# A change to a kernel

A Trainium2 kernel in Tile. Each change is traced through the code before it is run; then its result is given, and at the end why.

## The inputs

From the reference program:

~~~python
D_MODEL = 1024
BATCH = 1
SEQ = 1024
DEPTH = 2
DEC_BATCH = 8
DEC_SEQ = 8
PAST_LEN = 1024
PAGE_SIZE = 128
N_A_LAYERS = DEPTH // 2
N_B_LAYERS = DEPTH - N_A_LAYERS
EPS = 1e-6
A_HEADS = 8
A_DK = 128
A_DV = 128
CONV_W = 4
CHUNK = 64
A_QK_DIM = A_HEADS * A_DK
A_V_DIM = A_HEADS * A_DV
A_CONV_DIM = 2 * A_QK_DIM + A_V_DIM
A_PROJ_DIM = A_CONV_DIM + A_V_DIM + 2 * A_HEADS
B_GROUPS = ((128, 1), (512, 4), (2048, 16))
N_GROUPS = 3
B_HEADS = 16
B_DH = 64
B_KV_HEADS = 4
B_QPK = B_HEADS // B_KV_HEADS
B_BLOCK = 128
MAX_WINDOW = 2048
D_FF = -(-8 * D_MODEL // (3 * 256)) * 256
kernel_name = 'yoco_gated_deltanet_dilated_window_step'
_drawn_inputs = setup_inputs
def setup_inputs(seed: int = 0) -> dict:
    key = jax.random.key(seed)
    ks = jax.random.split(key, 20)
    f32 = jnp.float32
    win_buf = min(MAX_WINDOW, PAST_LEN)
    def nrm(k, shape, scale):
        return jax.random.normal(k, shape, f32) * scale
    dt = jnp.exp(jax.random.uniform(ks[11], (N_A_LAYERS, A_HEADS), f32, math.log(1e-3), math.log(1e-1)))
    return {
        'x_prompt': nrm(ks[0], (BATCH, SEQ, D_MODEL), 1.0),
        'x_sample': nrm(ks[1], (DEC_BATCH, DEC_SEQ, D_MODEL), 1.0),
        'state_conv': nrm(ks[2], (N_A_LAYERS, DEC_BATCH, CONV_W - 1, A_CONV_DIM), 1.0),
        'state_delta': nrm(ks[3], (N_A_LAYERS, DEC_BATCH, A_HEADS, A_DK, A_DV), 0.3),
        'cache_k': nrm(ks[4], (DEC_BATCH, win_buf, B_KV_HEADS, B_DH), 1.0),
        'cache_v': nrm(ks[5], (DEC_BATCH, win_buf, B_KV_HEADS, B_DH), 1.0),
        'norms': 1.0 + nrm(ks[6], (DEPTH, 4, D_MODEL), 0.05),
        'kv_norm': 1.0 + nrm(ks[7], (D_MODEL,), 0.05),
        'a_w_in': nrm(ks[8], (N_A_LAYERS, D_MODEL, A_PROJ_DIM), D_MODEL ** -0.5),
        'a_conv_w': nrm(ks[9], (N_A_LAYERS, CONV_W, A_CONV_DIM), CONV_W ** -0.5),
        'a_log': jnp.log(jax.random.uniform(ks[10], (N_A_LAYERS, A_HEADS), f32, 1.0, 16.0)),
        'a_dt_bias': dt + jnp.log(-jnp.expm1(-dt)),
        'a_o_gain': 1.0 + nrm(ks[12], (N_A_LAYERS, A_DV), 0.05),
        'a_w_out': nrm(ks[13], (N_A_LAYERS, A_V_DIM, D_MODEL), A_V_DIM ** -0.5),
        'b_w_kv': nrm(ks[14], (D_MODEL, 2 * B_KV_HEADS * B_DH), D_MODEL ** -0.5),
        'b_w_q': nrm(ks[15], (N_B_LAYERS, D_MODEL, N_GROUPS * B_HEADS * B_DH), D_MODEL ** -0.5),
        'b_w_o': nrm(ks[16], (N_B_LAYERS, B_HEADS * B_DH, D_MODEL), (B_HEADS * B_DH) ** -0.5),
        'ffn_w_in': nrm(ks[17], (DEPTH, D_MODEL, 2 * D_FF), D_MODEL ** -0.5),
        'ffn_w_out': nrm(ks[18], (DEPTH, D_FF, D_MODEL), D_FF ** -0.5),
    }
def setup_inputs(seed=0):
    import zlib
    import numpy as np
    out = dict(_drawn_inputs(seed))
    spreads = {}
    factors = {}
    for name, (base, spread) in spreads.items():
        noise = np.random.default_rng([zlib.crc32(name.encode()), seed]).standard_normal(out[name].shape)
        drawn = base * np.exp(spread * noise) if base else spread * noise
        out[name] = __import__('jax').numpy.asarray(drawn.astype(out[name].dtype))
    for name, factor in factors.items():
        out[name] = (out[name] * factor).astype(out[name].dtype)
    return out
~~~

## The kernel

This version passes the check below. Parts that the changes do not touch are left out, as marked.

~~~python
import math
import numpy as np
from contextlib import ExitStack, nullcontext
from functools import partial
from itertools import cycle, islice
import concourse.bass as bass
import concourse.tile as tile
from concourse import mybir
from concourse.masks import make_identity
from concourse._compat import with_exitstack
F32 = mybir.dt.float32
F32R = mybir.dt.float32r
# ... lines 13 to 18 left out
P = 128
D = 1024
KD = D // P
SP = 1024
DB, DL = 8, 8
SD = DB * DL
T = SP + SD
# ... lines 26 to 51 left out
def stream(*stages):
    live = [None] * len(stages)
    def push(item):
        live.insert(0, None if item is None else [item, None])
        live.pop()
        for s, x in zip(stages, live):
            if x is not None:
                x[1] = s(x[0], x[1])
            yield
    return push
class Net:
    def __init__(self, ctx, tc):
# ... lines 64 to 68 left out
        self.dram = ctx.enter_context(tc.tile_pool(name="dram", bufs=1, space=DRAM))
# ... lines 70 to 80 left out
    def weights(self, es, rb, wb, side=None):
        self.wpool = self.rpool = self.jpool = self.pool(es, "wpool", side)
        self.rb, self.wb = rb, wb
    def pool(self, es, name, side=None):
        return es.enter_context(self.tc.tile_pool(name=name, bufs=1, side=side, reuse_waits="tile"))
    def junk(self):
        return self.jpool.tile([P, D], BF16, tag="junk", name="junk", bufs=2)
    def bank(self, tag):
        return self.ps.tile([P, 512], F32, tag=f"b{next(self.tags[tag])}", name=tag)
# ... lines 90 to 124 left out
    def h_pool(self, es, side=None):
        self.hpool = es.enter_context(self.tc.tile_pool(name="hpool", bufs=1, side=side, reuse_waits="tile"))
# ... lines 127 to 160 left out
        self.nc.sync.dma_start(g, bass.AP(tensor=row.tensor, offset=row.offset, ap=[[0, P], [1, D]]))
# ... lines 162 to 209 left out
    def ffn_in(self, w_in, gd):
        nc, tc = self.nc, self.tc
        with ExitStack() as es:
            fa, fb = self.pool(es, "ffa"), self.pool(es, "ffb")
            def load(n):
                w = (fa, fb)[n % 2].tile([P, KD, 256], F32, name="w")
                c = n % 2 * FF + n // 2 * 256
                for j in (slice(0, 4), slice(4, 8)):
                    nc.sync.dma_start(w[:, j], w_in[j.start * P:j.stop * P, c:c + 256].rearrange("(k p) c -> p k c", p=P))
                return w
# ... lines 220 to 264 left out
            for blk in range(NF // 2):
                y = self.wide().rearrange("p (f x t) -> p f x t", f=2, x=2)
                for k in range(2):
                    n = 2 * blk + k
                    first = n == 0
# ... lines 270 to 285 left out
    def ffn_out(self, gd, w_out, grow_idx, xin, xout, after, last=2):
        nc, tc = self.nc, self.tc
        with ExitStack() as es:
# ... lines 289 to 295 left out
            for fs in blocks:
                gs, ws = [], []
                for f in fs:
# ... lines 299 to 308 left out
                    dec = [g[:, z:z + SD].rearrange("p (x t) -> p x t", x=2) for z in (SP, SP + SD)]
# ... lines 310 to 339 left out
    def mixer_weights(self, es, w_out):
        nc = self.nc
        w = []
        for nh in range(2):
            mp = self.pool(es, "mixw")
            w.append([mp.tile([P, KD, 512], F32R, name=f"mw{nh}_{x}") for x in ("hi", "lo")])
        def split():
            with self.tc.tile_pool(name="mixr", bufs=4, side="right", reuse_waits="tile") as rp:
# ... lines 348 to 356 left out
    def mixer_out(self, es, w, oT, grow_idx, xin, xout, after, late=False):
        nc = self.nc
        mp = es.enter_context(self.tc.tile_pool(name="mix", bufs=2, reuse_waits="tile"))
        grow = self.gain_rows(*grow_idx, mp)
        def load(tt):
            t0, p = tok(tt)
            o = mp.tile([P, KD, P], F32, name="o_in", bufs=1)
            s = mp.tile([P, KD, 2 * P], F32R, name="o_hl")
            for k in (slice(0, KD - 1), slice(KD - 1, KD)) if late and tt == PAIRS[0] else (slice(0, KD),):
                nc.sync.dma_start(o[:, k, :p], oT[k, :, t0:t0 + p].rearrange("k p t -> p k t"))
                nc.scalar.activation(s[:, k, :p], o[:, k, :p], AF.Copy)
                nc.vector.tensor_sub(s[:, k, p:2 * p], o[:, k, :p], s[:, k, :p])
            return s
# ... lines 370 to 410 left out
H = 8
# ... lines 412 to 416 left out
class Gdn:
    def gdn_masks(self, cp):
# ... lines 419 to 438 left out
        blocks(sel8, 8, DB, [])
# ... lines 440 to 452 left out
        U8 = new("U8", p=SD, shape=(2, DB, DL), val=1.0)
        for x in range(2):
            sel(U8[:, x], [[DL, DB], [1, DL]], 0, -1)
            sel(U8[:, x], [[-DL, DB], [0, DL]], 0, 1)
        D8 = new("D8", p=SD, shape=(32,))
        for r in range(0, SD, 32):
            nc.vector.tensor_mul(D8[r:r + 32], D0[r:r + 32], U8[r:r + 32, 0].rearrange("p b l -> p (b l)")[:, r:r + 32])
        L8 = new("L8", p=SD, shape=(DB, DL), val=1.0)
        sel(L8, [[-DL, DB], [-1, DL]], -1, 1)
        sel(L8, [[DL, DB], [0, DL]], DL - 1, -1)
        Q8 = new("Q8", shape=(DB, DB, DL), val=1.0)
        sel(Q8, [[-1, DB], [1, DB], [0, DL]], 0, 0, op=ALU.is_equal)
        return m
    def gdn(self, first, w_in, conv_w, a_log, dt_bias, o_gain, state_conv, state_delta, conv_p, conv_s, delta_p, delta_s,
            oT, tail, nheads=H):
        nc, tc = self.nc, self.tc
        qkv = self.dram.tile([H, 3, P, T], F32, name="qkv")
        on = self.dram.tile([H, P, T], F32, name="on")
        with ExitStack() as es:
            self.h_pool(es, side="right")
            hh = self.h_tiles()
            self.banks(mm=2, A=2, B=2, C=2)
            self.weights(es, 2, 2, side="right")
            cp = es.enter_context(tc.tile_pool(name="gdnc", bufs=1, side="right"))
            dp = es.enter_context(tc.tile_pool(name="gdnd", bufs=1, side="right"))
            ew = ExitStack()
            wk = ew.enter_context(tc.tile_pool(name="gdnw", bufs=1))
# ... lines 480 to 484 left out
            def room():
                tag = next(tags)
                return slot("room", tag, 1 if "T" in tag or tag == "N" else 2).rearrange("p a b -> p (a b)")
            first(hh, room, ("A", "B", "C"))
            cv, hist = self.gdn_conv_consts(cp, room, conv_w, state_conv)
            last = cp.tile([P, 24, 27], F32, name="last")
            m, st = {}, {}
            v = [{"hd": i, "state": state_delta[:, i].rearrange("b k v -> k b v")} for i in ORDER[:nheads]]
            def setup():
                m.update(self.gdn_masks(cp))
                st.update(self.gdn_stats(cp, dp, m, hh, w_in, a_log, dt_bias))
                yield 1.0
            def gates(step, room):
                return self.gdn_gates([g for g, j in GATES.items() if j == step and g < nheads], dp, hh, w_in, on, oT, v[-1], room)
            for i in range(nheads + 2):
                ts = []
                if i >= 2:
                    ts.append(self.gdn_scan(v[i - 2], wk, slot, m, st, og, qkv, delta_p, delta_s, on, oT))
                if 0 < i <= nheads:
                    ts.append(self.gdn_prep(v[i - 1], wk, slot, m, st, qkv))
                if i < nheads:
                    ts.append(self.gdn_dense(ORDER[i], dp, hh, w_in, cv, hist, last, qkv))
                if i == 0:
                    ts.append(setup())
                if i == nheads:
                    ts.append(self.gdn_conv_rows(dp, last, conv_p, conv_s))
                free = [slot("o", x).rearrange("p a b -> p (a b)")[:, :T] for x in ("N", "kT", "qT")] if i == nheads + 1 else []
                ts.append(gates(i, free))
                merge(*ts)
            ew.close()
            free = [dp.tile([P, XW], F32, tag=x, name="o")[:, :T] for x in ("xr", "yc")]
# ... lines 516 to 533 left out
    def gdn_proj(self, col, h, w_in):
        nc = self.nc
        hi, lo = h
        w = self.wtile(w_in[:, col:col + P].rearrange("(k p) c -> p k c", p=P), [P, KD, P])
        for n0, n in CHUNKS:
            ps = self.bank("mm")
            i = 0
            for k in range(KD):
                for a, b in ((w[0], hi), (w[0], lo), (w[1], hi)):
                    nc.tensor.matmul(ps[:, :n], a[:, k, :], b[:, k, n0:n0 + n], start=i == 0, stop=i == 23)
                    i += 1
                if k % 4 == 3 and k < 7:
                    yield None
            yield n0, n, ps
    def gdn_gates(self, heads, dp, h, w_in, on, oT, last, room=()):
        nc = self.nc
        for hd in heads:
            if hd == last["hd"]:
                f = last["gate"] = dp.tile([P, XW], F32, tag="xr", name="gate")
            else:
                f = dp.tile([P, T], F32, name="f", bufs=2)
                o = room.pop(0) if room else dp.tile([P, XW], F32, tag="yc", name="o")[:, :T]
                nc.sync.dma_start(o, on[hd])
            for x in self.gdn_proj((3 * H + hd) * P, h, w_in):
                if x:
                    n0, n, ps = x
                    nc.scalar.activation(f[:, n0:n0 + n], ps[:, :n], AF.Silu)
                    if hd != last["hd"]:
                        nc.gpsimd.tensor_tensor(f[:, n0:n0 + n], f[:, n0:n0 + n], o[:, n0:n0 + n], op=ALU.mult)
                yield 1 / 6 / len(heads)
            if hd != last["hd"]:
                nc.gpsimd.dma_start(oT[hd], f)
    def gdn_dense(self, hd, dp, h, w_in, cv, hist, last, qkv):
        nc = self.nc
        for x in range(3):
            tl = x * H + hd
            xr = dp.tile([P, XW], F32, name="xr")
            xd = xr[:, 3 + SP:XW].rearrange("p (b j) -> p b j", j=3 + DL)
            nc.gpsimd.memset(xr[:, 0:3], 0.0)
            nc.vector.tensor_copy(xd[:, :, 0:3], hist[:, tl].rearrange("p (b j) -> p b j", j=3))
            for y in self.gdn_proj(tl * P, h, w_in):
                if y:
                    n0, n, ps = y
                    a1 = min(n0 + n, SP)
                    nc.scalar.activation(xr[:, 3 + n0:3 + a1], ps[:, :a1 - n0], AF.Copy)
                    if n0 + n > SP:
                        nc.scalar.activation(xd[:, :, 3:], ps[:, a1 - n0:n].rearrange("p (b l) -> p b l", l=DL), AF.Copy)
                yield 1 / 18
            nc.gpsimd.tensor_copy(last[:, tl, 0:3], xr[:, SP:SP + 3])
            nc.gpsimd.tensor_copy(last[:, tl, 3:].rearrange("p (b j) -> p b j", j=3), xd[:, :, DL:])
            yc = dp.tile([P, XW], F32, name="yc")[:, :CW]
            w = lambda j: cv[:, j, tl:tl + 1]
            nc.scalar.activation(yc, xr[:, 0:CW], AF.Copy, scale=w(0))
            for j in range(1, 4):
                nc.vector.scalar_tensor_tensor(yc, xr[:, j:j + CW], w(j), yc, op0=ALU.mult, op1=ALU.add)
            f = dp.tile([P, T], F32, name="f", bufs=2)
            nc.scalar.activation(f[:, :SP], yc[:, :SP], AF.Silu)
            yd = bass.AP(tensor=yc.tensor, offset=yc.offset + SP + 3, ap=[list(yc.ap[0]), [3 + DL, DB], [1, DL]])
            nc.scalar.activation(f[:, SP:T].rearrange("p (b l) -> p b l", l=DL), yd, AF.Silu)
            nc.sync.dma_start(qkv[hd, x], f)
    def gdn_conv_rows(self, dp, last, conv_p, conv_s):
# ... lines 595 to 605 left out
    def gdn_stats(self, cp, dp, m, h, w_in, a_log, dt_bias):
# ... lines 607 to 618 left out
        bd = dp.tile([P, T], F32, name="f", bufs=2)
# ... lines 620 to 640 left out
        nc.sync.dma_start(ab[:, 0], bass.AP(tensor=a_log.tensor, offset=a_log.offset, ap=[[0, P], [1, H]]))
        nc.sync.dma_start(ab[:, 1], bass.AP(tensor=dt_bias.tensor, offset=dt_bias.offset, ap=[[0, P], [1, H]]))
        pv = pt[:, :NT * 16].rearrange("p (t x h) -> p t x h", x=2, h=H)
        for s, rows in ((slice(0, 8), P), (slice(8, 9), SD)):
            nc.vector.tensor_copy(braw[:rows, s], pv[:rows, s, 0])
            nc.vector.tensor_tensor(x[:rows, s], pv[:rows, s, 1], ab[:rows, 1][:, None, :].to_broadcast([rows, s.stop - s.start, H]), op=ALU.add)
# ... lines 647 to 651 left out
        nc.scalar.activation(t, t, AF.Ln, bias=1.0)
        nc.vector.tensor_single_scalar(x, x, 0.0, op=ALU.max)
        nc.vector.tensor_add(x, x, t)
        nc.vector.scalar_tensor_tensor(x, x, -1.0, ab[:, 0][:, None, :].to_broadcast([P, NT, H]), op0=ALU.mult, op1=ALU.mult)
        c["g"] = x
        xf = x.rearrange("p c h -> p (c h)")
        gd = cp.tile([SD, DB, H], F32, name="gd")
        nc.vector.tensor_tensor(gd, x[:SD, 8][:, None, :].to_broadcast([SD, DB, H]),
                                m["sel8"][:, :, None].to_broadcast([SD, DB, H]), op=ALU.mult)
        pc = self.bank("A")
        nc.tensor.matmul(pc[:, 0:64], m["U"], xf[:, 0:64], start=True, stop=True)
        nc.tensor.matmul(pc[:, 64:72], m["U8"].rearrange("p x b l -> p (x b l)"), x[:SD, 8], start=True, stop=True)
        nc.tensor.matmul(pc[:, 128:192], m["L"], xf[:, 0:64], start=True, stop=True)
        nc.tensor.matmul(pc[:SD, 192:200], m["L8"].rearrange("p b l -> p (b l)"), x[:SD, 8], start=True, stop=True)
        nc.tensor.matmul(pc[:, 256:320], m["ones"], xf[:, 0:64], start=True, stop=True)
        nc.tensor.matmul(pc[:, 320:384], m["ones"][:SD], gd.rearrange("p b h -> p (b h)"), start=True, stop=True)
# ... lines 668 to 672 left out
        nc.scalar.activation(kds[:SD, 8], pc[:SD, 192:200], AF.Exp)
# ... lines 674 to 677 left out
    def gdn_prep(self, v, wk, slot, m, st, qkv):
        nc = self.nc
        ident, hd = self.ident, v["hd"]
        def small(name, bufs=2):
# ... lines 682 to 684 left out
        bc = lambda col, s, rows=P, n=P: col[:rows, s][:, :, None].to_broadcast([rows, s.stop - s.start, n])
        rowsof = lambda c0: P if c0 < 8 else SD
# ... lines 687 to 708 left out
        for c0, c1 in GR:
# ... lines 710 to 717 left out
        for c0, c1 in GR:
# ... lines 719 to 735 left out
        for c0, c1 in GR:
# ... lines 737 to 770 left out
        def values():
            for s, n, ps in tpose(vT):
                nc.vector.tensor_tensor(vs[:n, s], ps, bc(ivk, s, n), op=ALU.mult)
                yield
# ... lines 775 to 784 left out
        for _ in vals:
            pass
        Dx = slot("Dx", bufs=2)
        for s, n in ((slice(0, 8), P), (slice(8, 9), SD)):
            k = s.stop - s.start
            nb = n // 16
            nc.vector.tensor_tensor(Dx[:n, s, :n].rearrange("p c (b j) -> p c b j", j=16),
                                    Dc[:n, s][:, :, None, :].to_broadcast([n, k, nb, 16]),
                                    m["sel16"][:n, None, :nb, None].to_broadcast([n, k, nb, 16]), op=ALU.mult)
        DT = slot("DT", "qT")
        g4 = lambda ps: ps.rearrange("p (c d) -> p c d", d=P)
        for c0, c1 in GR[:2]:
# ... lines 797 to 801 left out
        for b in (16, 32):
            Y = {}
            for c0, c1 in GR[:2]:
# ... lines 805 to 808 left out
                if b == 16:
                    nc.vector.tensor_tensor(Y[c0], g4(ps), m["M16"].rearrange("p a x b -> p (a x b)")[:, None, :].to_broadcast([P, 4, P]), op=ALU.mult)
# ... lines 811 to 831 left out
        for c0, c1 in GR[:2]:
# ... lines 833 to 844 left out
    def gdn_scan(self, v, wk, slot, m, st, og, qkv, delta_p, delta_s, on, oT):
# ... lines 846 to 848 left out
        ge, gam, ngam = st["ge"], st["gam"], st["ngam"]
        bc = lambda col, s, rows=P, n=P: col[:rows, s][:, :, None].to_broadcast([rows, s.stop - s.start, n])
        parts = ((slice(0, 8), P), (slice(8, 9), SD))
        def rtile(name, bufs=2):
# ... lines 853 to 858 left out
        nc.sync.dma_start(kT[:, :T], qkv[hd, 1])
        nc.sync.dma_start(qT[:, :T], qkv[hd, 0])
        o = vs
        S = None
        def decode():
            sd, kq = [], []
            for g in range(2):
                s_d, kqm = quad("s_d"), quad("kqm").rearrange("p b (x t) -> p b x t", x=2)
                sd.append(s_d)
                kq.append(kqm)
                nc.sync.dma_start(s_d, v["state"][:, 4 * g:4 * g + 4])
                q8 = m["Q8"][:, 4 * g:4 * g + 4].rearrange("p b c l -> p b (c l)")
                for x, f in ((0, kT), (1, qT)):
                    nc.gpsimd.tensor_tensor(kqm[:, :, x], f[:, None, SP:T].to_broadcast([P, 4, SD]), q8, op=ALU.mult)
# ... lines 873 to 879 left out
            nc.vector.scalar_tensor_tensor(r[:SD], p1[:SD, :P], ngam[:SD, 8, hd:hd + 1], vs[:SD, 8], op0=ALU.mult, op1=ALU.add)
            t = rtile("td", 1)
            nc.scalar.activation(t[SD:], p1[SD:, :P], AF.Copy, scale=gam[SD:, 8, hd:hd + 1])
            yield
            p2 = self.bank("C")
            nc.tensor.matmul(p2[:SD, :P], T2[:SD, 8, :SD], r[:SD], start=True, stop=True)
            u = rtile("ud", 1)
            nc.scalar.activation(u[:SD], p2[:SD, :P], AF.Copy, scale=bcol[:SD, 8:9])
            yield
            p4 = self.bank("C")
            nc.tensor.matmul(p4[:SD, :P], aT[:SD, 8, :SD], u[:SD], start=True, stop=True)
            nc.vector.tensor_add(o[:SD, 8], p4[:SD, :P], t[SD:])
            yield
            ums = []
            for g in range(2):
                b4 = slice(4 * g, 4 * g + 4)
                um = quad("um")[:SD]
                ums.append(um)
                nc.gpsimd.tensor_tensor(um, u[:SD][:, None, :].to_broadcast([SD, 4, P]),
                                        m["sel8"][:, b4, None].to_broadcast([SD, 4, P]), op=ALU.mult)
                nc.gpsimd.tensor_tensor(sd[g], sd[g], ge[:, 1, b4, hd][:, :, None].to_broadcast([P, 4, P]), op=ALU.mult)
            yield
            for g in range(2):
                b4 = slice(4 * g, 4 * g + 4)
                p3 = self.bank("C")
                w = p3.rearrange("p (b d) -> p b d", d=P)
                nc.tensor.matmul(w, kdec[:SD, 8], ums[g], start=True, stop=True)
# ... lines 907 to 909 left out
        dec = decode()
        for c in range(8):
            t0 = c * P
            r = vs[:, c]
            if c:
                p1 = self.bank("C")
                nc.tensor.matmul(p1[:, :P], kT[:, t0:t0 + P], S, start=True, stop=True)
                r = rtile("r")
                nc.vector.scalar_tensor_tensor(r, p1[:, :P], ngam[:, c, hd:hd + 1], vs[:, c], op0=ALU.mult, op1=ALU.add)
                yield 0.03
            p2 = self.bank("C")
            nc.tensor.matmul(p2[:, :P], T2[:, c], r, start=True, stop=True)
            u = rtile("u")
            nc.scalar.activation(u, p2[:, :P], AF.Copy, scale=bcol[:, c:c + 1])
            yield 0.03
            p3 = self.bank("C")
            nc.tensor.matmul(p3[:, :P], kdec[:, c], u, start=True, stop=True)
# ... lines 927 to 933 left out
            if c:
                nc.tensor.matmul(p4[:, P:2 * P], qT[:, t0:t0 + P], So, start=True, stop=True)
                t = rtile("t1")
                nc.scalar.activation(t, p4[:, P:2 * P], AF.Copy, scale=gam[:, c, hd:hd + 1])
                nc.vector.tensor_add(o[:, c], t, p4[:, :P])
            else:
                nc.vector.tensor_copy(o[:, c], p4[:, :P])
            next(dec, None)
            yield 0.03
        nc.sync.dma_start(delta_p[hd], S)
        for _ in dec:
            pass
        half = self.mhalf[:, :NT]
        ss, f = small("ss_o"), small("f_o")
        nc.gpsimd.memset(ss, 1.0)
# ... lines 949 to 962 left out
        for c0, c1 in GR:
# ... lines 964 to 975 left out
        if "gate" in v:
            nc.scalar.dma_start(oT[hd], ot[:, :T])
        else:
            nc.sync.dma_start(on[hd], ot[:, :T])
G = 3
NKV, QPK, DH = 4, 4, 64
DIL = (1, 4, 16)
WIN = (128, 512, 2048)
SLOPE = [[2.0 ** (-8.0 * (g * 16 + h + 1) / 48) for h in range(16)] for g in range(G)]
SLOPE = [[float(np.float32(x)) for x in r] for r in SLOPE]
FAR = 1e30
DCOL = 1176
def decode_bias():
# ... lines 989 to 993 left out
    out = np.empty((P, DCOL), np.float32)
# ... lines 995 to 1004 left out
class Attn:
# ... lines 1006 to 1008 left out
    def kv_proj(self, tt, h, w, kv, outs):
        nc = self.nc
        kc, vc, ks, vs = outs
# ... lines 1012 to 1023 left out
        nc.sync.dma_start(kv[t0:t0 + p, :], o[:p])
        kd, vd = (kc[t0:t0 + p], vc[t0:t0 + p]) if tt < 8 else (ks, vs)
        nc.sync.dma_start(kd, o[:p, :256])
        nc.sync.dma_start(vd, o[:p, 256:])
    def attn_prompt(self, ap, h, w_q, kv, qd, st, fr, oT):
        nc = self.nc
        dist = ap.tile([P, G, 256], F32, name="dist", bufs=1)
# ... lines 1031 to 1036 left out
        d2 = dist[:, 2, :P]
        nc.gpsimd.iota(d2, pattern=[[-16, P]], base=0, channel_multiplier=16, allow_small_or_imprecise_dtypes=True)
        nc.gpsimd.affine_select(out=d2, in_=d2, pattern=[[-1, P]], base=0, channel_multiplier=1, compare_op=ALU.is_ge, fill=FAR)
        nc.gpsimd.affine_select(out=d2.rearrange("p (c i) -> p c i", c=2), in_=d2.rearrange("p (c i) -> p c i", c=2),
                                pattern=[[64, 2], [0, 64]], base=63, channel_multiplier=-1, compare_op=ALU.is_ge, fill=FAR)
        units = [(kv_, g, pr) for kv_ in range(NKV) for g in range(G) for pr in range(2)]
        v = {}
        n = len(units)
        push = stream(*(partial(f, ap=ap, v=v, st=st) for f in (self.scores, self.rest, self.flip, self.outputs)))
        for i in range(n + 2):
            ts = []
            if i < n:
                ts.append(self.q_proj(units[i], ap, v, h, w_q, qd))
            if 0 < i <= n:
                ts.append(self.attend(units[i - 1], push, ap, v, kv, dist, i == n))
            if i > 1 and i % 6 == 1:
                last = self.combine(units[i - 2][0], ap, v, st, fr, oT, nc.gpsimd)
# ... lines 1054 to 1056 left out
    def q_proj(self, u, ap, v, h, w_q, qd):
        nc = self.nc
        kv_, g, pr = u
        hi, lo = h[:2]
        col = g * 1024 + (kv_ * 4 + pr * 2) * DH
        w = self.wtile(w_q[:, col:col + P].rearrange("(k p) c -> p k c", p=P), [P, KD, P], gain=self.gain[:, 4], eng=nc.gpsimd)
        d = DIL[g]
        qs = [ap.tile([P, SP], F32R, tag=f"qs{a}", name="qs") for a in range(2)]
        for n0, n in CHUNKS:
# ... lines 1066 to 1072 left out
            a1 = min(n0 + n, SP) - n0
            for a in range(2):
                src = ps[64 * a:64 * a + 64, :a1].rearrange("p (i r) -> p i r", r=d)
                def dst(rows):
                    return qs[a][rows].rearrange("p (r i) -> p i r", r=d)[:, n0 // d:(n0 + a1) // d, :]
                nc.scalar.activation(dst(slice(0, 64)), src, AF.Copy, scale=0.125)
                nc.vector.scalar_tensor_tensor(dst(slice(64, 128)), src, 0.125, dst(slice(0, 64)), op0=ALU.mult, op1=ALU.subtract)
            if n0 + n > SP:
                t = ap.tile([P, SD], F32, name="qdt")
                nc.scalar.activation(t, ps[:, a1:n], AF.Copy, scale=0.125)
                nc.sync.dma_start(qd[g, kv_, pr], t)
        v[u] = qs
    def load_kv(self, kv_, g, ap, kv):
# ... lines 1086 to 1088 left out
        for x, c in ((0, kv_ * DH), (1, kv_ * DH), (2, 256 + kv_ * DH)):
            o = kv.offset + c
            if g == 0:
                nc.sync.dma_start(t[:, :, x], bass.AP(tensor=kv.tensor, offset=o, ap=[[512, P], [512 * P, 8], [1, DH]]))
            elif g == 1:
                for r in range(4):
                    nc.sync.dma_start(t[:, 2 * r:2 * r + 2, x],
                                      bass.AP(tensor=kv.tensor, offset=o + r * 512, ap=[[4 * 512, P], [4 * 512 * P, 2], [1, DH]]))
            else:
                for c in range(2):
                    nc.sync.dma_start(t[64 * c:64 * c + 64, :, x],
                                      bass.AP(tensor=kv.tensor, offset=o + c * 512, ap=[[16 * 512, 64], [2 * 512, 8], [1, DH]]))
# ... lines 1101 to 1103 left out
        kh = ap.tile([P, SP], F32R, name="kh")
        kl = ap.tile([P, SP], F32R, name="kl")
# ... lines 1106 to 1113 left out
    def attend(self, u, push, ap, v, kv, dist, last):
        nc = self.nc
        kv_, g, pr = u
        if pr == 0:
            v["kv", g] = self.load_kv(kv_, g, ap, kv)
        bias = ap.tile([P, 2, 256], F32, name="bias")
        w = P if g == 2 else 256
        for a in range(2):
            nc.scalar.activation(bias[:, a, :w], dist[:, g, :w], AF.Copy, scale=-SLOPE[g][kv_ * 4 + pr * 2 + a])
        stat = ap.tile([P, 2, 2, 8], F32, name="stat")
        x = (u, v.pop(u), v["kv", g], bias, stat)
        for b in range(8):
            for _ in push((x, b)):
                yield 1 / 32
        if last:
            for i in range(3):
                for _ in push(None):
                    pass
    @staticmethod
    def span(g, b):
        first = b == 0 if g == 0 else b % 2 == 0 if g == 1 else True
        return (b, 1) if first else (b - 1, 2)
    def scores(self, i, _, ap, v, st):
        nc = self.nc
        ((kv_, g, pr), qs, (kh, kl, vh), bias, stat), b = i
# ... lines 1139 to 1146 left out
        for a in range(2):
            m = stat[:, 0, a, b:b + 1]
            nc.vector.tensor_tensor_reduce(out=s[:, a, :n], in0=ps[:, a, :n], in1=bias[:, a, bo:bo + n], scale=-1.0,
                                           scalar=FAR, op0=ALU.add, op1=ALU.min, accum_out=m)
            nc.scalar.activation(s[:, a, :n], s[:, a, :n], AF.Exp, bias=m, scale=-1.0, accum_out=stat[:, 1, a, b:b + 1])
        return s
    def rest(self, i, p, ap, v, st):
        return p
    def flip(self, i, p, ap, v, st):
        nc = self.nc
        ((kv_, g, pr), qs, kvs, bias, stat), b = i
# ... lines 1158 to 1167 left out
    def outputs(self, i, parts, ap, v, st):
        nc = self.nc
        ((kv_, g, pr), qs, (kh, kl, vh), bias, stat), b = i
        k0, nk = self.span(g, b)
        if b == 0:
            v["o", kv_, pr, g] = ap.tile([P, SP], F32, tag="og", name="og", bufs=7)
        if b % 2 == 0:
            v["po"] = self.bank("o").rearrange("p (b a q) -> p b a q", b=2, a=2)
        o, po = v["o", kv_, pr, g], v["po"]
        seq = [(k0 + j, x[:, j]) for j in range(nk) for x in parts]
        for j, (kb, x) in enumerate(seq):
            nc.tensor.matmul(po[:, b % 2], vh[:, kb].rearrange("p x d -> p (x d)"), x, start=j == 0, stop=j == len(seq) - 1)
        if b % 2:
            t = ap.tile([64, 2, 2, P], F32, name="ot")
            nc.scalar.activation(t, po[64:], AF.Copy)
            for a in range(2):
# ... lines 1184 to 1190 left out
                x0, x1 = po[:64, :, a], t[:, :, a]
# ... lines 1192 to 1195 left out
        if b == 7:
            pst = self.bank("tr")
            nc.tensor.transpose(pst[:32, :P], stat.rearrange("p x a b -> p (x a b)"), self.ident)
            row = ap.tile([32, P], F32, name="srow")
            nc.vector.tensor_copy(row, pst[:32, :P])
            for x in range(2):
                nc.sync.dma_start(st[kv_, g, x, 2 * pr:2 * pr + 2].rearrange("a (b q) -> (a b) q", q=P), row[16 * x:16 * x + 16])
    def combine(self, kv_, ap, v, st, fr, oT, eng):
        nc = self.nc
        R = 32
        yield 0.35 if kv_ < NKV - 1 else 0.01
        t = ap.tile([R, 2, G, P], F32, name="mst", bufs=1)
        for g, d in enumerate(DIL):
            n = P // d
            if g == 0:
                nc.sync.dma_start(t[:, :, g], st[kv_, g].rearrange("x a (c i) -> (a c) x i", i=P))
                continue
            for x in range(2):
                for a in range(4):
                    src = st[kv_, g, x, a]
                    nc.sync.dma_start(t[8 * a:8 * a + 8, x, g].rearrange("p (r i) -> p r i", r=d),
                                      bass.AP(tensor=src.tensor, offset=src.offset, ap=[[n, 8], [1024 // d, d], [1, n]]))
# ... lines 1218 to 1226 left out
        w = ap.tile([R, G, P], F32, name="cw", bufs=1)
        for g in range(G):
# ... lines 1229 to 1238 left out
        for g in range(G):
            nc.vector.tensor_mul(w[:, g], w[:, g], L)
        for a in range(4):
            nc.sync.dma_start(fr[kv_, a].rearrange("g (c i) -> c g i", i=P), w[8 * a:8 * a + 8])
        yield 0.1
        if kv_ < NKV - 1:
            def room():
                return ap.tile([P, 512], F32, name="f")
        else:
            free = [ap.tile([P, SP], F32, tag=t, name="f") for t in ("qs0", "qs1", "kh") for i in range(2)]
            parts = iter([x[:, h:h + 512] for x in free for h in (0, 512)])
            def room():
                return next(parts)
        for pr in range(2):
            acc = None
            for g in range(G):
                o = v.pop(("o", kv_, pr, g))
                for h in range(0, SP, 512):
                    c = slice(h, h + 512)
                    f = room()
                    src = fr[kv_, 2 * pr, g]
                    nc.sync.dma_start(f, bass.AP(tensor=src.tensor, offset=src.offset + h, ap=[[G * SP, 2], [0, 64], [1, 512]]))
                    eng.tensor_tensor(o[:, c], o[:, c], f, op=ALU.mult)
                    yield 0.025
                    if g:
                        eng.tensor_add(acc[:, c], acc[:, c], o[:, c])
                        yield 0.025
                acc = acc if g else o
            (nc.sync if kv_ < NKV - 1 else nc.gpsimd).dma_start(oT[kv_ * 2 + pr, :, :SP], acc)
    def attn_decode(self, es, kv, qd, cache_k, cache_v, dbias, oT):
        nc, tc = self.nc, self.tc
        if True:
            dp = es.enter_context(tc.tile_pool(name="dec", bufs=2, side="right", reuse_waits="tile"))
            bias = dp.tile([P, DCOL], F32, name="dbias", bufs=1)
            nc.sync.dma_start(bias, dbias)
            qb = dp.tile([P, G, 2, DB, 2, DL, 4], F32, name="qb", bufs=1)
            nc.gpsimd.memset(qb.rearrange("p g j b k l q -> p (g j b k l q)"), 0.0)
            qt = dp.tile([P, G, NKV, 2, SD], F32, name="qt", bufs=1)
            nc.sync.dma_start(qt.rearrange("p g k r t -> p (g k r) t"), qd.rearrange("g k r p t -> p (g k r) t"))
            for g in range(G):
                for k in range(NKV):
                    for p in range(4):
                        a = p % 2
                        k2 = k % 2
                        nc.vector.tensor_copy(qb[64 * k2:64 * k2 + 64, g, k // 2, :, k2, :, p],
                                              qt[64 * a:64 * a + 64, g, k, p // 2].rearrange("q (b l) -> q b l", l=DL))
            oo = dp.tile([P, 8, DB, DL], F32, name="oo", bufs=1)
            po = []
            def load(b, _):
                if b < len(first):
                    return first[b]
                loads = []
                for src, c0, nm, n in ((cache_k, 0, "kc", 2), (cache_v, 256, "vc", 3)):
                    t = dp.tile([P, 7, 256], F32, name=nm, bufs=n)
                    o = src.offset + b * 1024 * 256
                    for i in range(2):
                        nc.sync.dma_start(t[:, i], bass.AP(tensor=src.tensor, offset=o + i * 256 * 256, ap=[[16 * 256, 16], [256, 8], [1, 256]]))
                    nc.sync.dma_start(t[:, 2:6], bass.AP(tensor=src.tensor, offset=o + 512 * 256, ap=[[256, P], [256 * P, 4], [1, 256]]))
                    nc.sync.dma_start(t[:DL, 6], kv[SP + b * DL:SP + (b + 1) * DL, c0:c0 + 256])
                    loads.append(t)
                return loads
            def values(b, x):
                vc, s = x
                if b % 4 == 0:
                    po.append(self.bank("o").rearrange("p (b j r) -> p b j r", b=4, j=2))
                self.dec_values(b, dp, vc, s, po[-1][:, b % 4])
                if b % 4 == 3:
                    for kv_ in range(NKV):
                        for a in range(2):
                            k = kv_ % 2
                            src = po[-1][64 * k:64 * k + 64, :, kv_ // 2, 32 * k:32 * k + 32].rearrange("p b (l h a) -> p a h b l", l=DL, a=2)[:, a]
                            for h in range(2):
                                nc.vector.tensor_copy(oo[64 * a:64 * a + 64, 2 * kv_ + h, b - 3:b + 1], src[:, h])
            first = []
            for b in range(2):
                first.append(load(b, None))
            yield
            push = stream(load, lambda b, x: (x[1], self.dec_probs(b, dp, x[0], qb, bias)), values)
            for b in (0, 1, 2, 3, 4, 5, 6, 7, None, None):
                for _ in push(b):
                    pass
                yield 1 / 10
            nc.sync.dma_start(oT[:, :, SP:T].rearrange("k p t -> p k t"), oo.rearrange("p k b l -> p k (b l)"))
    def dec_probs(self, b, dp, kc, qb, bias):
        nc = self.nc
        ident = self.ident
        kt = dp.tile([P, 2, 784], F32, name="kt")
        for j in range(2):
            for i0, i1 in ((0, 4), (4, 7)):
                ps = self.bank("tr")
                for i in range(i0, i1):
                    p = P if i < 6 else DL
                    nc.tensor.transpose(ps[:, (i - i0) * P:(i - i0) * P + p], kc[:p, i, j * P:(j + 1) * P], ident[:p, :p])
                n = 512 if i0 == 0 else 264
                if j == 0:
                    nc.scalar.activation(kt[:, j, i0 * P:i0 * P + n], ps[:, :n], AF.Copy)
                else:
                    nc.vector.tensor_copy(kt[:, j, i0 * P:i0 * P + n], ps[:, :n])
        b1, b2, b3 = self.bank("s1"), self.bank("s2"), self.bank("s3")
        st = dp.tile([P, 4], F32, name="dst")
        for j in range(2):
            new = kt[:, j, 256:784].rearrange("p (i c) -> p i c", c=16)[:, :, :8]
            for g, ps, c, rhs in ((1, b1, 0, kt[:, j, 256:512]), (2, b1, 256, kt[:, j, 0:256]), (1, b2, 0, kt[:, j, 512:776]),
                                  (0, b2, 264, kt[:, j, 640:776]), (2, b3, 0, new)):
                n = 264 if c == 0 and ps is not b1 else 136 if ps is b2 else 256
                out = ps[64 * j:64 * j + 64, c:c + n]
                if ps is b3:
                    out = out.rearrange("p (i c) -> p i c", c=8)
                nc.tensor.matmul(out, qb[:, g, j, b].rearrange("p k l q -> p (k l q)"), rhs, start=True, stop=True)
        s = dp.tile([P, DCOL], F32, name="ds")
        for i, (ps, c0, n) in enumerate(((b1, 0, 512), (b2, 512, 400), (b3, 912, 264))):
            nc.vector.tensor_tensor_reduce(out=s[:, c0:c0 + n], in0=ps[:, :n], in1=bias[:, c0:c0 + n], scale=-1.0, scalar=FAR,
                                           op0=ALU.add, op1=ALU.min, accum_out=st[:, i:i + 1])
        m = dp.tile([P, 3], F32, name="dm")
        nc.vector.tensor_reduce(m[:, 0:1], st[:, :3], axis=AX.X, op=ALU.min)
        nc.scalar.activation(s, s, AF.Exp, bias=m[:, 0:1], scale=-1.0, accum_out=m[:, 1:2])
        nc.vector.reciprocal(m[:, 2:3], m[:, 1:2])
        nc.vector.tensor_add(s[:, 640:776], s[:, 640:776], s[:, 776:912])
        for c, n, e in ((0, 256, 912), (512, 272, 1040)):
            v = s[:, c:c + n].rearrange("p (i c) -> p i c", c=16)[:, :, :8]
            nc.vector.tensor_tensor(v, v, s[:, e:e + n // 2].rearrange("p (i c) -> p i c", c=8), op=ALU.add)
        nc.vector.tensor_scalar_mul(s[:, :776], s[:, :776], m[:, 2:3])
        return s
    def dec_values(self, b, dp, vc, s, po):
        nc = self.nc
        pt = dp.tile([P, 7, P], F32, name="dpt")
        src = (256, 384, 0, 128, 512, 640, 768)
        for i0, i1 in ((0, 4), (4, 7)):
            ps = self.bank("tr")
            for i in range(i0, i1):
                p = P if i < 6 else DL
                nc.tensor.transpose(ps[:p, (i - i0) * P:(i - i0 + 1) * P], s[:, src[i]:src[i] + p], self.ident)
            n = min(i1, 6) - i0
            nc.scalar.activation(pt[:, i0:i0 + n].rearrange("p i q -> p (i q)"), ps[:, :n * P], AF.Copy)
            if i1 == 7:
                nc.vector.tensor_copy(pt[:DL, 6], ps[:DL, 2 * P:3 * P])
        for j in range(2):
            for i in range(7):
                p = P if i < 6 else DL
                nc.tensor.matmul(po[:, j], vc[:p, i, j * P:(j + 1) * P], pt[:p, i, 64 * j:64 * j + 64], start=i == 0, stop=i == 6)
class Trunk(Net, Gdn, Attn):
    def run(self, a, dbias, outs):
# ... lines 1381 to 1387 left out
        def scratch(name):
            t = dram(name, [T, D])
            return rows(t[:SP], t[SP:T])
# ... lines 1391 to 1393 left out
        oT = dram("oT", [KD, P, T])
        def first(h, room, banks):
            grow = self.gain_rows(0, 0, None, g=room()[:, :D])
            def load(tt, _):
                x = room()[:tok(tt)[1], :D]
                nc.sync.dma_start(x, x0(tt))
                return self.scale(tt, x, grow, room()[:, :D])
            staged(range(NT), load, lambda tt, xn: self.turn(tt, xn, h, banks[tt % len(banks)]))
# ... lines 1402 to 1407 left out
        self.gdn(first, a["a_w_in"][0], a["a_conv_w"][0], a["a_log"][0], a["a_dt_bias"][0], a["a_o_gain"][0],
                 a["state_conv"][0], a["state_delta"][0], conv_p[0, 0], conv_s[0], delta_p[0, 0], delta_s[0], oT, tail)
        def into(gain, box):
            def scale(tt, x):
                if not box:
                    box.extend(self.h_tiles())
                    box.append(gain and self.gain_rows(*gain, self.rpool, "pre"))
                return self.scale(tt, x, box[2])
            return scale, lambda tt, xn: self.turn(tt, xn, box[:2], "sm")
        def fast(gain):
            box = []
            def stow(tt, x):
                if not box:
                    box.append(self.gain_rows(*gain, self.rpool, "pre"))
# ... lines 1422 to 1428 left out
        with ExitStack() as eh:
# ... lines 1430 to 1444 left out
            kv = dram("kv", [T, 512])
            qd = dram("qd", [G, NKV, 2, P, SD])
# ... lines 1447 to 1455 left out
            ap = ea.enter_context(tc.tile_pool(name="att", bufs=2, reuse_waits="tile"))
            with ExitStack() as es:
                self.weights(es, 2, 2, side="right")
                self.banks(mm=2, sc=2, tr=2, o=2)
                rest = self.attn_prompt(ap, h2, a["b_w_q"][0], kv, qd, dram("st", [NKV, G, 2, 4, SP]), dram("fr", [NKV, 4, G, SP]), oT)
# ... lines 1461 to 1487 left out
def tile_yoco_step(ctx, tc, *aps):
    args = dict(zip(_INS, aps))
    dbias, outs = aps[len(_INS)], aps[len(_INS) + 1:]
    ctx.enter_context(tc.nc.allow_non_contiguous_dma(reason="strided rows of weights, states and caches"))
    Trunk(ctx, tc).run(args, dbias, outs)
_INS = ['x_prompt', 'x_sample', 'state_conv', 'state_delta', 'cache_k', 'cache_v', 'norms', 'kv_norm', 'a_w_in', 'a_conv_w',
# ... lines 1494 to 1496 left out
def kernel(**inputs):
# ... lines 1498 to 1502 left out
    for name in _INS + ["decode_bias"]:
        x = np.ascontiguousarray(inputs[name]) if name in inputs else decode_bias()
        arrays[f"in_{name}_dram"] = x
        args.append(nc.dram_tensor(f"in_{name}_dram", x.shape, mybir.dt.from_np(x.dtype), kind="ExternalInput").ap())
    for i, shape in enumerate(_OUTS):
        args.append(nc.dram_tensor(f"out_{i}_dram", shape, F32, kind="ExternalOutput").ap())
# ... lines 1509 to 1512 left out
~~~

## The check

Each version is built for the chip and then run in the instruction-level simulator with its race detector on. The run must end, and the outputs must be finite and agree with the reference within bounds. A version can fail by a data race, a semaphore race, a deadlock, NaN or inf, wrong values, a read of memory that it has not written, or a refusal by the build. The simulator fills memory that was never written with NaN and refuses most reads of bytes that still belong to an earlier tile. Tile gives a tile its slot at its first write; tiles of one tag take their slots in the order in which the code first writes them, while other ready work may be reordered; a deadlock over slots is found when the kernel is built.

## Change 1, to the kernel above

~~~diff
--- before.py
+++ after.py
@@ -542,7 +542,7 @@
                 for a, b in ((w[0], hi), (w[0], lo), (w[1], hi)):
                     nc.tensor.matmul(ps[:, :n], a[:, k, :], b[:, k, n0:n0 + n], start=i == 0, stop=i == 23)
                     i += 1
-                if k % 4 == 3 and k < 7:
+                if k < 7:
                     yield None
             yield n0, n, ps
     def gdn_gates(self, heads, dp, h, w_in, on, oT, last, room=()):
@@ -560,7 +560,7 @@
                     nc.scalar.activation(f[:, n0:n0 + n], ps[:, :n], AF.Silu)
                     if hd != last["hd"]:
                         nc.gpsimd.tensor_tensor(f[:, n0:n0 + n], f[:, n0:n0 + n], o[:, n0:n0 + n], op=ALU.mult)
-                yield 1 / 6 / len(heads)
+                yield 1 / 24 / len(heads)
             if hd != last["hd"]:
                 nc.gpsimd.dma_start(oT[hd], f)
     def gdn_dense(self, hd, dp, h, w_in, cv, hist, last, qkv):
@@ -578,7 +578,7 @@
                     nc.scalar.activation(xr[:, 3 + n0:3 + a1], ps[:, :a1 - n0], AF.Copy)
                     if n0 + n > SP:
                         nc.scalar.activation(xd[:, :, 3:], ps[:, a1 - n0:n].rearrange("p (b l) -> p b l", l=DL), AF.Copy)
-                yield 1 / 18
+                yield 1 / 72
             nc.gpsimd.tensor_copy(last[:, tl, 0:3], xr[:, SP:SP + 3])
             nc.gpsimd.tensor_copy(last[:, tl, 3:].rearrange("p (b j) -> p b j", j=3), xd[:, :, DL:])
             yc = dp.tile([P, XW], F32, name="yc")[:, :CW]
@@ -895,7 +895,7 @@
                 b4 = slice(4 * g, 4 * g + 4)
                 um = quad("um")[:SD]
                 ums.append(um)
-                nc.gpsimd.tensor_tensor(um, u[:SD][:, None, :].to_broadcast([SD, 4, P]),
+                nc.vector.tensor_tensor(um, u[:SD][:, None, :].to_broadcast([SD, 4, P]),
                                         m["sel8"][:, b4, None].to_broadcast([SD, 4, P]), op=ALU.mult)
                 nc.gpsimd.tensor_tensor(sd[g], sd[g], ge[:, 1, b4, hd][:, :, None].to_broadcast([P, 4, P]), op=ALU.mult)
             yield
@@ -916,7 +916,9 @@
                 nc.tensor.matmul(p1[:, :P], kT[:, t0:t0 + P], S, start=True, stop=True)
                 r = rtile("r")
                 nc.vector.scalar_tensor_tensor(r, p1[:, :P], ngam[:, c, hd:hd + 1], vs[:, c], op0=ALU.mult, op1=ALU.add)
-                yield 0.03
+                yield 0.02
+                next(dec, None)
+                yield 0.01
             p2 = self.bank("C")
             nc.tensor.matmul(p2[:, :P], T2[:, c], r, start=True, stop=True)
             u = rtile("u")
@@ -938,7 +940,6 @@
                 nc.vector.tensor_add(o[:, c], t, p4[:, :P])
             else:
                 nc.vector.tensor_copy(o[:, c], p4[:, :P])
-            next(dec, None)
             yield 0.03
         nc.sync.dma_start(delta_p[hd], S)
         for _ in dec:
@@ -1203,7 +1204,7 @@
     def combine(self, kv_, ap, v, st, fr, oT, eng):
         nc = self.nc
         R = 32
-        yield 0.35 if kv_ < NKV - 1 else 0.01
+        yield 0.4 if kv_ < NKV - 1 else 0.01
         t = ap.tile([R, 2, G, P], F32, name="mst", bufs=1)
         for g, d in enumerate(DIL):
             n = P // d
@@ -1267,58 +1268,57 @@
             (nc.sync if kv_ < NKV - 1 else nc.gpsimd).dma_start(oT[kv_ * 2 + pr, :, :SP], acc)
     def attn_decode(self, es, kv, qd, cache_k, cache_v, dbias, oT):
         nc, tc = self.nc, self.tc
-        if True:
-            dp = es.enter_context(tc.tile_pool(name="dec", bufs=2, side="right", reuse_waits="tile"))
-            bias = dp.tile([P, DCOL], F32, name="dbias", bufs=1)
-            nc.sync.dma_start(bias, dbias)
-            qb = dp.tile([P, G, 2, DB, 2, DL, 4], F32, name="qb", bufs=1)
-            nc.gpsimd.memset(qb.rearrange("p g j b k l q -> p (g j b k l q)"), 0.0)
-            qt = dp.tile([P, G, NKV, 2, SD], F32, name="qt", bufs=1)
-            nc.sync.dma_start(qt.rearrange("p g k r t -> p (g k r) t"), qd.rearrange("g k r p t -> p (g k r) t"))
-            for g in range(G):
-                for k in range(NKV):
-                    for p in range(4):
-                        a = p % 2
-                        k2 = k % 2
-                        nc.vector.tensor_copy(qb[64 * k2:64 * k2 + 64, g, k // 2, :, k2, :, p],
-                                              qt[64 * a:64 * a + 64, g, k, p // 2].rearrange("q (b l) -> q b l", l=DL))
-            oo = dp.tile([P, 8, DB, DL], F32, name="oo", bufs=1)
-            po = []
-            def load(b, _):
-                if b < len(first):
-                    return first[b]
-                loads = []
-                for src, c0, nm, n in ((cache_k, 0, "kc", 2), (cache_v, 256, "vc", 3)):
-                    t = dp.tile([P, 7, 256], F32, name=nm, bufs=n)
-                    o = src.offset + b * 1024 * 256
-                    for i in range(2):
-                        nc.sync.dma_start(t[:, i], bass.AP(tensor=src.tensor, offset=o + i * 256 * 256, ap=[[16 * 256, 16], [256, 8], [1, 256]]))
-                    nc.sync.dma_start(t[:, 2:6], bass.AP(tensor=src.tensor, offset=o + 512 * 256, ap=[[256, P], [256 * P, 4], [1, 256]]))
-                    nc.sync.dma_start(t[:DL, 6], kv[SP + b * DL:SP + (b + 1) * DL, c0:c0 + 256])
-                    loads.append(t)
-                return loads
-            def values(b, x):
-                vc, s = x
-                if b % 4 == 0:
-                    po.append(self.bank("o").rearrange("p (b j r) -> p b j r", b=4, j=2))
-                self.dec_values(b, dp, vc, s, po[-1][:, b % 4])
-                if b % 4 == 3:
-                    for kv_ in range(NKV):
-                        for a in range(2):
-                            k = kv_ % 2
-                            src = po[-1][64 * k:64 * k + 64, :, kv_ // 2, 32 * k:32 * k + 32].rearrange("p b (l h a) -> p a h b l", l=DL, a=2)[:, a]
-                            for h in range(2):
-                                nc.vector.tensor_copy(oo[64 * a:64 * a + 64, 2 * kv_ + h, b - 3:b + 1], src[:, h])
-            first = []
-            for b in range(2):
-                first.append(load(b, None))
-            yield
-            push = stream(load, lambda b, x: (x[1], self.dec_probs(b, dp, x[0], qb, bias)), values)
-            for b in (0, 1, 2, 3, 4, 5, 6, 7, None, None):
-                for _ in push(b):
-                    pass
-                yield 1 / 10
-            nc.sync.dma_start(oT[:, :, SP:T].rearrange("k p t -> p k t"), oo.rearrange("p k b l -> p k (b l)"))
+        dp = es.enter_context(tc.tile_pool(name="dec", bufs=2, side="right", reuse_waits="tile"))
+        bias = dp.tile([P, DCOL], F32, name="dbias", bufs=1)
+        nc.sync.dma_start(bias, dbias)
+        qb = dp.tile([P, G, 2, DB, 2, DL, 4], F32, name="qb", bufs=1)
+        nc.gpsimd.memset(qb.rearrange("p g j b k l q -> p (g j b k l q)"), 0.0)
+        qt = dp.tile([P, G, NKV, 2, SD], F32, name="qt", bufs=1)
+        nc.sync.dma_start(qt.rearrange("p g k r t -> p (g k r) t"), qd.rearrange("g k r p t -> p (g k r) t"))
+        for g in range(G):
+            for k in range(NKV):
+                for p in range(4):
+                    a = p % 2
+                    k2 = k % 2
+                    nc.vector.tensor_copy(qb[64 * k2:64 * k2 + 64, g, k // 2, :, k2, :, p],
+                                          qt[64 * a:64 * a + 64, g, k, p // 2].rearrange("q (b l) -> q b l", l=DL))
+        oo = dp.tile([P, 8, DB, DL], F32, name="oo", bufs=1)
+        po = []
+        def load(b, _):
+            if b < len(first):
+                return first[b]
+            loads = []
+            for src, c0, nm, n in ((cache_k, 0, "kc", 2), (cache_v, 256, "vc", 3)):
+                t = dp.tile([P, 7, 256], F32, name=nm, bufs=n)
+                o = src.offset + b * 1024 * 256
+                for i in range(2):
+                    nc.sync.dma_start(t[:, i], bass.AP(tensor=src.tensor, offset=o + i * 256 * 256, ap=[[16 * 256, 16], [256, 8], [1, 256]]))
+                nc.sync.dma_start(t[:, 2:6], bass.AP(tensor=src.tensor, offset=o + 512 * 256, ap=[[256, P], [256 * P, 4], [1, 256]]))
+                nc.sync.dma_start(t[:DL, 6], kv[SP + b * DL:SP + (b + 1) * DL, c0:c0 + 256])
+                loads.append(t)
+            return loads
+        def values(b, x):
+            vc, s = x
+            if b % 4 == 0:
+                po.append(self.bank("o").rearrange("p (b j r) -> p b j r", b=4, j=2))
+            self.dec_values(b, dp, vc, s, po[-1][:, b % 4])
+            if b % 4 == 3:
+                for kv_ in range(NKV):
+                    for a in range(2):
+                        k = kv_ % 2
+                        src = po[-1][64 * k:64 * k + 64, :, kv_ // 2, 32 * k:32 * k + 32].rearrange("p b (l h a) -> p a h b l", l=DL, a=2)[:, a]
+                        for h in range(2):
+                            nc.vector.tensor_copy(oo[64 * a:64 * a + 64, 2 * kv_ + h, b - 3:b + 1], src[:, h])
+        first = []
+        for b in range(2):
+            first.append(load(b, None))
+        yield
+        push = stream(load, lambda b, x: (x[1], self.dec_probs(b, dp, x[0], qb, bias)), values)
+        for b in (0, 1, 2, 3, 4, 5, 6, 7, None, None):
+            for _ in push(b):
+                pass
+            yield 1 / 10
+        nc.sync.dma_start(oT[:, :, SP:T].rearrange("k p t -> p k t"), oo.rearrange("p k b l -> p k (b l)"))
     def dec_probs(self, b, dp, kc, qb, bias):
         nc = self.nc
         ident = self.ident
~~~

### Trace

1. The diff, hunk by hunk.
 - `gdn_proj`: `if k % 4 == 3 and k < 7` becomes `if k < 7`, so more `yield None` fall inside one accumulation group in a "mm" bank.
 - `gdn_gates`: the yielded weight goes from `1 / 6 / len(heads)` to `1 / 24 / len(heads)`.
 - `gdn_dense`: the weight goes from `1 / 18` to `1 / 72`.
 - `gdn_scan.decode`: the `um` product moves from `nc.gpsimd` to `nc.vector`; tiles `um`, `u`, `sel8`.
 - `gdn_scan` chunk loop: `next(dec, None)` moves from the end of every chunk to after `r` in chunks with `c > 0`; banks tagged "C", tiles `td`, `ud`, `r`, `u`, quads.
 - `combine`: first weight 0.35 becomes 0.4.
 - `attn_decode`: `if True:` removed and the body dedented.

2. `gdn_proj` yields. Before, k in 0..7 yielded None at k = 3 only, since k = 7 fails `k < 7`. Each chunk therefore gave 1 None plus 1 result, 2 yields. Now k = 0..6 give 7 Nones plus the result, 8 yields. With three CHUNKS (1/6 over 2 yields per chunk agrees with 3 chunks) a projection gives 24 yields. The gate weight 1/24 per head sums to 1; dense gives 3 x 24 = 72 yields at 1/72, summing to 1. The consumers: `for x in self.gdn_proj(...)`, `if x:` and `if y:` skip None, and each yields once per item. The totals agree.

3. Can the finer yields break the accumulation group? The 24 matmuls of one group use `start=i == 0` and `stop=i == 23` on one bank `ps`. Between them other generators now issue matmuls. The Trainium skill's PSUM page says a start matmul clears the written bits of its whole 2 KiB bank on the quadrants it writes, so a harmful interleave needs another tile in that same bank. `self.bank("mm")` cycles two tags under `banks(mm=2, A=2, B=2, C=2)`, eight banks of [P, 512] F32, exactly 2 KiB each. Users of "mm" in the printed code are `gdn_dense` and `gdn_gates`, both through `gdn_proj`.

4. Could dense and gates run together and hold two mm banks, with a third requested? Each generator holds one open `ps` at a time; the reading activations are issued before the next `bank("mm")`. Two generators can alternate: dense opens b0, gates opens b1, dense finishes b0 and asks for the next tag. `next(self.tags[tag])` is drawn in order of code execution; a third call returns b0's tag, whose earlier tile was filled. If dense ran through two chunks while gates stayed open on b1, dense's second chunk would take b0 and its third b1, still open. Then the b1 tile's first write waits for the release of gates' tile, whose remaining matmuls come later in TensorE program order: a cycle is conceivable. This demands that dense proceed two chunks while gates progresses less than one. Does finer slicing make this reachable? Under the old code the mid-chunk yield existed already, with 2 steps per chunk.

5. The rate question by numbers. `merge` is in the left-out lines; the weights suggest it advances the generator with the least progress. Dense has 9 chunks per step, each 8/72 = 1/9. Gates with one head has 3 chunks, each 8/24 = 1/3; with two heads, 6 chunks of 1/6. Before: dense chunk 2/18 = 1/9, gates chunk 2/6 = 1/3, the same rates. So with one gate head, if dense and gates run together, dense would go through about three chunks while gates goes through one, in both versions. For one gate head, dense at progress 0 to 1/9 uses b0, gates holds b1 until 1/3, and dense's next bank is b0, then its third is b1 at progress 2/9 while gates is still open. In the old version the gates chunk was open between its first yield (after k = 3) and its second step: open for progress 0 to 1/6, during which dense passes from chunk 0 to chunk 1. Now it opens at 0 and issues k = 7 on its eighth step, when its progress is 7/24 = 0.29.

6. Run it. Step 1: dense opens b0 (k = 0), progress 1/72; gates opens b1, progress 1/24. Dense finishes chunk 0 at step 8 (progress 1/9 = 0.111). At step 9 it opens the next tag, b0, whose tile was read by the activation issued after step 8. It finishes at step 16 (0.222). Step 17 opens a tile of tag b1, started when dense's progress is 0.222. Gates then has made about 0.222/0.0417, some 5 or 6 steps, so k = 0..5 at most; k = 6 and 7 are not issued. Dense's start matmul on the new b1 tile comes in program order ahead of gates' k = 6, 7 matmuls on the old b1 tile. The new tile's first write needs the old tile released; release needs all of its accessors, and those matmuls and the Silu are written later.

7. Was it harmless before by the same run? Old: dense step 1 opens b0 (1/18 = 0.056); gates opens b1 (1/6 = 0.167). Dense step 2 ends chunk 0 (0.111); step 3 opens b0 (0.167); a tie or one more dense step ends it (0.222). Gates, at 0.167, is then least and ends its b1 group before dense's step 5 asks for b1. The old weights close it; the new ones do not, under a least-progress merge.

8. Is the cycle certain? It depends on two left-out things: `merge` and `GATES` (which heads fall in which step). With two gate heads per step the chunk is open for 7/48 = 0.146 of progress; dense covers 0.146 x 9 = 1.3 chunks, so the third request lies beyond it in some phases only. With eight heads over a few of the ten steps, both densities are possible. When i = 8, 9 there is no dense and no rival. TensorE instructions of independent tiles may be reordered by Tile, but slots of one tag follow code order: the old tile's first write is already done and its remaining matmuls are ready work, so the scheduler may issue k = 6, 7 ahead of the blocked start matmul. Reordering closes the cycle: dense's b1 tile simply waits, while gates' own instructions depend on nothing from dense's blocked tile except shared slots such as the weight tiles.

9. Shared weight tiles: `wtile` with two buffers each. Dense's later weights wait on its own earlier matmuls; gates' weights are already written for the open group. No link leads from the open group back to the blocked tile. The suspicion in steps 6 to 8 closes on the ready-work rule, leaving at most lost overlap.

10. `um` on VectorE: `u[:SD]`, `sel8` and `um` all start at partition 0 in SBUF, F32, two tensor inputs in one quadrant. The Trainium skill's VectorE page ties its hang to differing quadrants, so it does not apply. Tile inserts the wait on the activation that writes `u`.

11. `decode` advance: formerly 8 calls, c = 0..7; now 7, c = 1..7, and `for _ in dec: pass` drains the rest. The call falls after `r` is issued, when p1 has been read, so no "C" bank is held with unissued accessors. Inside decode, p1, p2 and p4 are read before their yields as far as printed; `r`, `td`, `ud` are separately allocated, and `r` in decode is allocated in lines left out. If it shares tag "r" with the chunk's `r`, the order is chunk r written, decode r written, chunk r read, with `bufs=2`: two live tiles fit two slots. `um` and `sd` quads keep their order.

12. `S` is written and read in the chunk loop only, and `o = vs` overlays `vs[:SD, 8]`, read in decode before the later `o[:SD, 8]` write. `combine` only shifts interleaving: the "og" tag has 7 slots and a generator starting at 0.4 pops its six tiles later. New og tiles come at b == 0 in `outputs`, delayed by the stream; the 0.35 start already lets the next kv's first unit allocate, and the six old tiles' readers are still written afterwards as ready work. The dedent keeps every line; `es` holds the pool.

13. Forecast: the weights sum as before, operands are legal, and the drain completes decode. If dense and gates run together, the riskiest new access is the start matmul on a reused "mm" bank while a gates group is open; it is closed by slot release ordering with ready work free to go first. A deadlock over slots remains the main alternative; a pass is forecast.

Verdict before the run: it passes the check (chance of passing: 73 in 100).

### Result

The version passed the check.

## Why change 1 passed

A near version produced NaN or inf:

~~~text
NonfiniteError: st_17180 has 1024 nan elements, 100%
~~~

From that version to this one (the hunks that bear on the fault; 7 others are left out):

~~~diff
--- before.py
+++ after.py
@@ -1043,5 +1044,5 @@
         v = {}
         n = len(units)
-        push = stream(*(partial(f, ap=ap, v=v, st=st) for f in (self.scores, self.rest, self.rest, self.flip, self.outputs)))
+        push = stream(*(partial(f, ap=ap, v=v, st=st) for f in (self.scores, self.rest, self.flip, self.outputs)))
         for i in range(n + 2):
             ts = []
@@ -1125,7 +1126,7 @@
         for b in range(8):
             for _ in push((x, b)):
-                yield 1 / 40
+                yield 1 / 32
         if last:
-            for i in range(4):
+            for i in range(3):
                 for _ in push(None):
                     pass
@@ -1204,5 +1205,5 @@
         nc = self.nc
         R = 32
-        yield 0.35 if kv_ < NKV - 1 else 0.01
+        yield 0.4 if kv_ < NKV - 1 else 0.01
         t = ap.tile([R, 2, G, P], F32, name="mst", bufs=1)
         for g, d in enumerate(DIL):
~~~

The place most easily broken is `combine`, which reads `st` while the stream of the next unit is still writing it. `combine` starts at i = 7 beside `attend` of `units[6]`, when the last blocks of `units[5]` = (0, 2, 1) are still in the stream. The rows of `st` for that unit are written in `outputs` at `if b == 7`.

In this version `stream` has four stages, so block 7 reaches `outputs` in the third push, after 11 yields of `1 / 32`: 0.344. `yield 0.4` holds the reads back beyond that; even 0.35 was enough. `merge` is left out, and least-progress order is assumed.

The near version had five stages. Block 7 reached `outputs` in the fourth push, after 19 yields of `1 / 40`: 0.475, later than its 0.35. The DMA from `st[kv_, g, x, a]` was therefore traced before its writer. The deciding rule is the order in which the code issues the two: a read written ahead of its write has no earlier writer to wait for. `src` holds SP = 1024 elements, which matches "1024 nan elements, 100%"; the row is likely a = 2 of group 2, as the message does not name the pair. Five stages with 0.4 was not run; by the count it would still read early.

On a chip. No chip run of this version is shown, and a pass in the simulator leaves that open.

The trace in hindsight. The forecast was right. Step 13 rested mainly on the "mm" bank argument, closed in step 8 by letting ready work go first. That rests on the left-out `merge` and `GATES`; the run settles that no deadlock arose.

Step 12 is incomplete in "`combine` only shifts interleaving": a shift there can decide whether `st` is read before `outputs` writes it. Here 0.35 and 0.4 both lie beyond 11/32 = 0.344, so this change keeps that order, but the step did not count it. It weighed only the "og" slots and never the DRAM rows. It is false in "`S` is written and read in the chunk loop only": `nc.sync.dma_start(delta_p[hd], S)` reads it after the loop. Step 13 is false in "the weights sum as before" for `combine`, whose printed yields go from 0.95 to 1.0. Step 11 rested on decode lines left out. The pass settles the doubts over "r" and the quads for the checker.

To carry over. When a generator's starting weight or a stream's depth changes, count the yields up to the last write of each DRAM scratch row and compare that progress with the point where the other generator issues its read.
